# A change to a kernel

A Trainium2 kernel in Tile. Each change is traced through the code before it is run; then its result is given, and at the end why.

## The inputs

From the reference program:

~~~python
D_MODEL = 1024
BATCH = 1
SEQ = 1024
DEPTH = 1
MIX_WIDTH = D_MODEL
ATT_WIDTH = MIX_WIDTH // 2
GMLP_WIDTH = MIX_WIDTH - ATT_WIDTH
ATT_HEAD_DIM = 64
N_ATT_HEADS = ATT_WIDTH // ATT_HEAD_DIM
N_GMLP_GROUPS = 8
GMLP_GROUP_DIM = GMLP_WIDTH // N_GMLP_GROUPS
CHUNK = 128
Q_BLOCK = 128
D_FF = 2816
CONV_WIDTH = 3
EPS = 1e-6
Q_END = ATT_WIDTH
K_END = 2 * ATT_WIDTH
V_END = 3 * ATT_WIDTH
U_END = V_END + GMLP_WIDTH
G_END = U_END + GMLP_WIDTH
IN_COLS = G_END + N_ATT_HEADS
kernel_name = "fox_gmlp_convffn_hybrid"
_drawn_inputs = setup_inputs
def setup_inputs(seed: int = 0) -> dict:
    key = jax.random.key(seed)
    ks = jax.random.split(key, 16)
    f32 = jnp.float32
    x = jax.random.normal(ks[0], (BATCH, SEQ, D_MODEL), f32)
    norm_mix_g = 1.0 + 0.02 * jax.random.normal(ks[1], (DEPTH, D_MODEL), f32)
    w_in = jax.random.normal(ks[2], (DEPTH, D_MODEL, IN_COLS), f32) * D_MODEL ** -0.5
    b_forget = 2.0 + 0.5 * jax.random.normal(ks[3], (DEPTH, N_ATT_HEADS), f32)
    gmlp_norm_g = 1.0 + 0.02 * jax.random.normal(ks[4], (DEPTH, GMLP_WIDTH), f32)
    w_spatial = jax.random.normal(ks[5], (DEPTH, N_GMLP_GROUPS, CHUNK, CHUNK), f32) * CHUNK ** -0.5
    b_spatial = 1.0 + 0.1 * jax.random.normal(ks[6], (DEPTH, N_GMLP_GROUPS, CHUNK), f32)
    w_out = jax.random.normal(ks[7], (DEPTH, MIX_WIDTH, D_MODEL), f32) * MIX_WIDTH ** -0.5
    norm_ffn_g = 1.0 + 0.02 * jax.random.normal(ks[8], (DEPTH, D_MODEL), f32)
    w_up = jax.random.normal(ks[9], (DEPTH, D_MODEL, 2 * D_FF), f32) * D_MODEL ** -0.5
    conv_w = jax.random.normal(ks[10], (DEPTH, CONV_WIDTH, 2 * D_FF), f32) * CONV_WIDTH ** -0.5
    conv_b = 0.01 * jax.random.normal(ks[11], (DEPTH, 2 * D_FF), f32)
    w_down = jax.random.normal(ks[12], (DEPTH, D_FF, D_MODEL), f32) * D_FF ** -0.5
    norm_final_g = 1.0 + 0.02 * jax.random.normal(ks[13], (D_MODEL,), f32)
    return {"x": x, "norm_mix_g": norm_mix_g, "w_in": w_in, "b_forget": b_forget,
            "gmlp_norm_g": gmlp_norm_g, "w_spatial": w_spatial, "b_spatial": b_spatial,
            "w_out": w_out, "norm_ffn_g": norm_ffn_g, "w_up": w_up, "conv_w": conv_w,
            "conv_b": conv_b, "w_down": w_down, "norm_final_g": norm_final_g}
def setup_inputs(seed=0):
    import zlib
    import numpy as np
    out = dict(_drawn_inputs(seed))
    spreads = {}
    factors = {'norm_mix_g': 3.543,
     'gmlp_norm_g': 8.0,
     'norm_ffn_g': 4.552,
     'conv_b': 22.153,
     'norm_final_g': 7.537}
    for name, (base, spread) in spreads.items():
        noise = np.random.default_rng([zlib.crc32(name.encode()), seed]).standard_normal(out[name].shape)
        drawn = base * np.exp(spread * noise) if base else spread * noise
        out[name] = __import__('jax').numpy.asarray(drawn.astype(out[name].dtype))
    for name, factor in factors.items():
        out[name] = (out[name] * factor).astype(out[name].dtype)
    return out
~~~

## The kernel

This version passes the check below.

~~~python
from contextlib import ExitStack
import concourse.bass as bass
import concourse.tile as tile
from concourse import mybir
from concourse.masks import make_identity
from concourse._compat import with_exitstack
F32 = mybir.dt.float32
F32R = mybir.dt.float32r
BF16 = mybir.dt.bfloat16
AF = mybir.ActivationFunctionType
ALU = mybir.AluOpType
AX = mybir.AxisListType
P = 128
EPS = 1e-6
BIG = 3.0e38
NFF = 22
C_G1, C_G2, C_GF, C_BS, C_CW = 0, 8, 16, 24, 32
C_CB = C_CW + 44 * 3
C_N = C_CB + 44
@with_exitstack
def block_kernel(ctx: ExitStack, tc: tile.TileContext, xT, xtok, wtm, wqk, wf, cpk, bfv,
                 ggain, wsp, wout, wup, wdn, outT):
    nc = tc.nc
    act, dve, pool, pe, sp = nc.scalar, nc.vector, nc.gpsimd, nc.tensor, nc.sync
    cst = ctx.enter_context(tc.tile_pool(name="cst", bufs=1))
    sml = ctx.enter_context(tc.tile_pool(name="sml", bufs=8))
    big = ctx.enter_context(tc.tile_pool(name="big", bufs=1))
    drm = ctx.enter_context(tc.tile_pool(name="drm", bufs=1, space=bass.MemoryType.DRAM))
    psd = ctx.enter_context(tc.tile_pool(name="psd", bufs=2, space=bass.MemoryType.PSUM))
    psb = ctx.enter_context(tc.tile_pool(name="psb", bufs=4, space=bass.MemoryType.PSUM))
    uid = [0]
    def nm(s):
        uid[0] += 1
        return f"{s}_{uid[0]}"
    BUFS = {"x1": 4, "x2": 4, "t3": 1, "t2": 1, "t01": 1, "pt": 3, "V": 4, "H": 4, "G": 4, "A": 2,
            "whl": 2, "raw": 3}
    def sb(tag, shape, dt=F32):
        return big.tile(shape, dt, tag=tag, bufs=BUFS[tag], name=nm(tag))
    def bank():
        return psb.tile([P, 512], F32, tag="b", name=nm("pb"))
    def dbl():
        return psd.tile([P, 1024], F32, tag="d", name=nm("pd"))
    def f32(ap):
        return ap.bitcast(F32)
    cp = cst.tile([P, C_N], F32, name="cp")
    sp.dma_start(out=cp, in_=cpk)
    g1 = cp[:, C_G1:C_G1 + 8]
    g2 = cp[:, C_G2:C_G2 + 8]
    gf = cp[:, C_GF:C_GF + 8]
    bs = cp[:, C_BS:C_BS + 8]
    eps = cst.tile([P, 1], F32, name="eps")
    one = cst.tile([P, 1], F32, name="one")
    lim = cst.tile([P, 1], F32, name="lim")
    dve.memset(eps, EPS)
    dve.memset(one, 1.0)
    dve.memset(lim, BIG)
    ident = cst.tile([P, P], F32, name="ident")
    make_identity(nc, ident)
    identb = cst.tile([P, P], BF16, name="identb")
    dve.tensor_copy(identb, ident)
    maskb = cst.tile([P, P], BF16, name="maskb")
    pool.memset(maskb, 0.0)
    pool.affine_select(out=maskb, in_=maskb, pattern=[[-1, P]], compare_op=ALU.is_ge,
                       fill=BIG, base=0, channel_multiplier=1)
    ones = cst.tile([P, P], F32R, name="ones")
    pool.memset(f32(ones), 1.0)
    bf_sb = cst.tile([8, 1], F32, name="bf_sb")
    rstd1 = cst.tile([P, 8], F32, name="rstd1")
    ss1 = cst.tile([P, 8], F32, name="ss1")
    ncq = cst.tile([P, 8, 8], F32, name="ncq")
    qd = drm.tile([8, 2, 64, 1024], F32, name="qd")
    kd = drm.tile([8, 2, 64, 1024], F32, name="kd")
    rbd = drm.tile([8, P], F32, name="rbd")
    ncd = drm.tile([8, 1024], F32, name="ncd")
    XTAG = [("x1", "x1"), ("x1", "x1"), ("x2", "x2"), ("x2", "x2"), ("t3",), ("t2",), ("t01", "pt"), ("pt", "pt")]
    def xtile(k):
        if len(XTAG[k]) == 1:
            t = sb(XTAG[k][0], [P, 2, 1024], F32R)
            return t[:, 0, :], t[:, 1, :]
        return tuple(sb(g, [P, 1024], F32R) for g in XTAG[k])
    X = [None] * 8
    def load_x(k):
        xr = sb("raw", [P, 1024])
        X[k] = xtile(k)
        parts = [(0, 512), (512, 1024)] if k == 0 else [(0, 1024)]
        for a, b in parts:
            sp.dma_start(out=xr[:, a:b], in_=xT[k * P:(k + 1) * P, a:b])
        for a, b in parts:
            act.activation(X[k][0][:, a:b], xr[:, a:b], AF.Copy, scale=g1[:, k:k + 1])
            dve.scalar_tensor_tensor(out=X[k][1][:, a:b], in0=xr[:, a:b], scalar=g1[:, k:k + 1],
                                     in1=f32(X[k][0][:, a:b]), op0=ALU.mult, op1=ALU.subtract)
    def split_w(src, hl, hi_eng="act", lo_eng="dve"):
        h, l = hl
        if hi_eng == "act":
            act.copy(h, src)
        elif hi_eng == "pool":
            pool.tensor_copy(h, src)
        else:
            dve.tensor_copy(h, src)
        eng = dve if lo_eng == "dve" else pool
        eng.tensor_tensor(out=l, in0=src, in1=f32(h), op=ALU.subtract)
    def tm_block(bi, first, evac):
        d0, d1 = dbl(), dbl()
        banks = [bank() for _ in range(4)] + [d0[:, 0:512], d0[:, 512:1024],
                                              d1[:, 0:512], d1[:, 512:1024]]
        for kk in range(4):
            if first:
                load_x(2 * kk)
            wr = sb("raw", [P, 2, 512])
            whl = sb("whl", [P, 2, 2, 512], F32R)
            if first and kk == 0:
                for j in range(2):
                    sp.dma_start(out=wr[:, j, :], in_=wtm[bi, kk, :, j, :])
                    split_w(wr[:, j, :], (whl[:, 0, j, :], whl[:, 1, j, :]))
            else:
                sp.dma_start(out=wr, in_=wtm[bi, kk])
                split_w(wr, (whl[:, 0], whl[:, 1]))
            if first:
                load_x(2 * kk + 1)
            for j in range(2):
                k = 2 * kk + j
                for tt in range(8):
                    xs = slice(tt * P, (tt + 1) * P)
                    pe.matmul(banks[tt], X[k][0][:, xs], whl[:, 0, j, :], start=(k == 0), stop=False)
                    pe.matmul(banks[tt], X[k][0][:, xs], whl[:, 1, j, :], start=False, stop=False)
                    pe.matmul(banks[tt], X[k][1][:, xs], whl[:, 0, j, :], start=False, stop=(k == 7))
        for tt in range(8):
            evac(tt, banks[tt])
    def rstd_pass():
        for c in range(4):
            xa = sb("A", [P, 2, 1024])
            sp.dma_start(out=xa, in_=xtok[2 * c * P:(2 * c + 2) * P, :].rearrange("(j p) d -> p j d", p=P))
            for j in range(2):
                tt = 2 * c + j
                act.activation(xa[:, j, :], xa[:, j, :], AF.Square, accum_out=ss1[:, tt:tt + 1])
        act.activation(rstd1, ss1, AF.Sqrt, bias=eps[:, 0:1], scale=1.0 / 1024)
        dve.reciprocal(rstd1, rstd1)
    vgt = []
    def evac_vg(tt, ps):
        if tt % 4 == 0:
            vgt.append(sb("G", [P, 4, 512]))
        act.activation(vgt[tt // 4][:, tt % 4, :], ps, AF.Gelu_apprx_tanh, scale=rstd1[:, tt:tt + 1])
    ut = []
    def evac_u(tt, ps):
        if tt % 4 == 0:
            ut.append(sb("A", [P, 4, 512]))
        act.activation(ut[tt // 4][:, tt % 4, :], ps, AF.Gelu_apprx_tanh, scale=rstd1[:, tt:tt + 1])
    V = []
    def evac_v(tt, ps):
        if tt % 2 == 0:
            V.append(sb("V", [P, 2, 8, 2, 64], F32R))
        v = V[tt // 2]
        p3 = ps.rearrange("p (h d) -> p h d", h=8)
        act.activation(v[:, tt % 2, :, 0, :], p3, AF.Copy, scale=rstd1[:, tt:tt + 1])
        dve.scalar_tensor_tensor(out=v[:, tt % 2, :, 1, :], in0=p3, scalar=rstd1[:, tt:tt + 1],
                                 in1=f32(v[:, tt % 2, :, 0, :]), op0=ALU.mult, op1=ALU.subtract)
    pend = []
    tm_block(0, True, lambda tt, ps: pend.append((tt, ps)))
    rstd_pass()
    for tt, ps in pend:
        evac_vg(tt, ps)
    vgs = [None] * 4
    def gate_norm():
        gms = cst.tile([P, 64], F32, name="gms")
        gg = sb("raw", [P, 512])
        sp.dma_start(out=gg, in_=ggain.to_broadcast((P, 512)))
        for hf in range(2):
            sq = sb("G", [P, 4, 512])
            pool.tensor_tensor(out=sq, in0=vgt[hf], in1=vgt[hf], op=ALU.mult)
            dve.tensor_reduce(out=gms[:, hf * 32:(hf + 1) * 32],
                              in_=sq.rearrange("p t (g d) -> p (t g) d", d=64), axis=AX.X, op=ALU.add)
        act.activation(gms, gms, AF.Sqrt, bias=eps[:, 0:1], scale=1.0 / 64)
        dve.reciprocal(gms, gms)
        for c in range(4):
            vgs[c] = sb("H", [P, 2, 2, 8, 64], F32R)
        for hf in range(2):
            v3 = vgt[hf].rearrange("p t (g d) -> p (t g) d", d=64)
            dve.tensor_tensor(out=v3, in0=v3,
                              in1=gms[:, hf * 32:(hf + 1) * 32].unsqueeze(2).to_broadcast((P, 32, 64)),
                              op=ALU.mult)
            pool.tensor_tensor(out=vgt[hf], in0=vgt[hf], in1=gg.unsqueeze(1).to_broadcast((P, 4, 512)),
                               op=ALU.mult)
            for c in range(4):
                src = vgt[hf][:, :, c * P:(c + 1) * P].rearrange("p t (g d) -> p g t d", g=2)
                h = vgs[c][:, 0, :, hf * 4:hf * 4 + 4, :]
                l = vgs[c][:, 1, :, hf * 4:hf * 4 + 4, :]
                act.copy(h, src)
                dve.tensor_tensor(out=l, in0=src, in1=f32(h), op=ALU.subtract)
    gate_norm()
    tm_block(1, False, evac_u)
    rb = sb("G", [P, 1024])
    pst = bank()
    pe.transpose(pst[0:8, 0:P], rstd1, ident)
    rbt = sb("raw", [8, P])
    dve.tensor_copy(rbt, pst[0:8, 0:P])
    sp.dma_start(out=rbd, in_=rbt)
    sp.dma_start(out=rb, in_=rbd.rearrange("a b -> (a b)").unsqueeze(0).to_broadcast((P, 1024)))
    tm_block(2, False, evac_v)
    def forget():
        wf_sb = sb("raw", [P, 8, 8])
        sp.dma_start(out=wf_sb, in_=wf)
        sp.dma_start(out=bf_sb, in_=bfv)
        wf_hl = sb("raw", [P, 8, 64], F32R)
        pool.memset(f32(wf_hl), 0.0)
        dve.tensor_copy(wf_hl[:, :, 0:8], wf_sb)
        dve.tensor_tensor(out=wf_hl[:, :, 32:40], in0=wf_sb, in1=f32(wf_hl[:, :, 0:8]), op=ALU.subtract)
        z = sb("raw", [8, 1024])
        e = sb("raw", [8, 1024])
        for hf in range(2):
            ts_ = slice(hf * 512, hf * 512 + 512)
            ps = bank()
            for k in range(8):
                for s in range(2):
                    pe.matmul(ps[0:64, :], wf_hl[:, k, :], X[k][s][:, ts_], start=(k == 0 and s == 0),
                              stop=(k == 7 and s == 1))
            act.copy(z[:, ts_], ps[32:40, :])
            dve.tensor_tensor(out=z[:, ts_], in0=ps[0:8, :], in1=z[:, ts_], op=ALU.add)
        dve.tensor_tensor(out=z, in0=z, in1=rb[0:8, :], op=ALU.mult)
        dve.tensor_scalar(out=z, in0=z, scalar1=bf_sb[:, 0:1], scalar2=None, op0=ALU.add)
        dve.scalar_tensor_tensor(out=e, in0=z, scalar=-1.0, in1=z, op0=ALU.mult, op1=ALU.max)
        act.activation(e, e, AF.Exp, scale=-1.0)
        act.activation(e, e, AF.Ln, bias=one[0:8, 0:1])
        dve.tensor_scalar(out=z, in0=z, scalar1=-1.0, scalar2=0.0, op0=ALU.mult, op1=ALU.max)
        dve.tensor_tensor(out=z, in0=z, in1=e, op=ALU.add)
        dve.tensor_tensor_scan(out=e, data0=z, data1=z, initial=0.0, op0=ALU.add, op1=ALU.bypass)
        sp.dma_start(out=ncd, in_=e)
        ps = bank()
        for tt in range(8):
            pe.transpose(ps[:, tt * 8:(tt + 1) * 8], e[:, tt * P:(tt + 1) * P], ident[0:8, 0:8])
        dve.tensor_copy(ncq, ps[:, 0:64])
    forget()
    sgT = [None] * 4
    def spatial():
        wr = sb("raw", [P, 8, P])
        sp.dma_start(out=wr, in_=wsp)
        pool.affine_select(out=wr, in_=wr, pattern=[[0, 8], [1, P]], compare_op=ALU.is_ge,
                           fill=0.0, base=0, channel_multiplier=-1)
        ws = sb("whl", [P, 2, 8, P], F32R)
        split_w(wr, (ws[:, 0], ws[:, 1]))
        for g in range(8):
            c, j = g // 2, g % 2
            ps = bank()
            pe.matmul(ps, ws[:, 0, g, :], vgs[c][:, 0, j], start=True, stop=False)
            pe.matmul(ps, ws[:, 0, g, :], vgs[c][:, 1, j], start=False, stop=False)
            pe.matmul(ps, ws[:, 1, g, :], vgs[c][:, 0, j], start=False, stop=True)
            for hf in range(2):
                u3 = ut[hf][:, :, g * 64:(g + 1) * 64]
                dve.scalar_tensor_tensor(out=u3, in0=ps[:, hf * 256:(hf + 1) * 256].rearrange("p (t d) -> p t d", d=64),
                                         scalar=bs[:, g:g + 1], in1=u3, op0=ALU.add, op1=ALU.mult)
        for c in range(4):
            sgT[c] = sb("G", [P, 2, 1024], F32R)
            for hf in range(2):
                ps = bank()
                for t in range(4):
                    pe.transpose(ps[:, t * P:(t + 1) * P], ut[hf][:, t, c * P:(c + 1) * P], ident)
                o = slice(hf * 512, hf * 512 + 512)
                act.copy(sgT[c][:, 0, o], ps)
                dve.tensor_tensor(out=sgT[c][:, 1, o], in0=ps, in1=f32(sgT[c][:, 0, o]), op=ALU.subtract)
    def qk_proj(p):
        for w in range(2):
            wr = sb("raw", [P, 1024])
            sp.dma_start(out=wr, in_=wqk[2 * p + w])
            whl = sb("whl", [P, 2, 1024], F32R)
            split_w(wr, (whl[:, 0], whl[:, 1]))
            ps = dbl()
            for k in range(8):
                ks = slice(k * P, (k + 1) * P)
                for wi, xi in ((0, 0), (0, 1), (1, 0)):
                    for hf in range(2):
                        o = slice(hf * 512, hf * 512 + 512)
                        pe.matmul(ps[:, o], whl[:, wi, ks], X[k][xi][:, o], start=(k == 0 and wi == 0 and xi == 0),
                                  stop=(k == 7 and wi == 1))
            st = sb("H", [P, 2, 1024])
            dve.scalar_tensor_tensor(out=st[:, 1, :], in0=ps, scalar=(-0.125 if w == 0 else 1.0), in1=rb,
                                     op0=ALU.mult, op1=ALU.mult)
            act.copy(st[:, 0, :].bitcast(F32R), st[:, 1, :])
            pool.tensor_tensor(out=st[:, 1, :], in0=st[:, 1, :], in1=st[:, 0, :], op=ALU.subtract)
            dst = qd if w == 0 else kd
            for j in range(2):
                sp.dma_start(out=dst[2 * p + j].rearrange("s d t -> d s t"), in_=st[j * 64:(j + 1) * 64])
    qk_proj(0)
    spatial()
    for p in range(1, 4):
        qk_proj(p)
    attT = [None] * 4
    hT = [None] * 4
    TTAG = ["t01", "t01", "t2", "t3"]
    def att_head(h, order=(0, 1, 2, 3)):
        p, hh = h // 2, h % 2
        A, B = sb("x1", [P, 1024], F32R), sb("x1", [P, 1024], F32R)
        nck, B2 = sb("x2", [P, 1024]), sb("x2", [P, 1024], F32R)
        sp.dma_start(out=f32(A), in_=qd[h].rearrange("s d t -> (s d) t"))
        sp.dma_start(out=f32(B), in_=kd[h].rearrange("s d t -> (s d) t"))
        sp.dma_start(out=nck, in_=ncd[h:h + 1, :].to_broadcast((P, 1024)))
        sp.dma_start(out=f32(B2[0:64, :]), in_=kd[h, 1])
        sp.dma_start(out=f32(B2[64:128, :]), in_=kd[h, 0])
        if hh == 0:
            attT[p] = sb("A" if p < 2 else "G", [P, 2, 1024], F32R)
        po = None
        for i in order:
            w1, w2 = (2 * i + 1) * P, (2 * i + 2) * P
            tp = sb(TTAG[i], [P, w1 + w2])
            tj = (tp[:, 0:w1], tp[:, w1:w1 + w2])
            if i < 2:
                pd = dbl()
                pss = (pd[:, 0:512], pd[:, 512:1024])
            for jj in range(2):
                j = 2 * i + jj
                n = (j + 1) * P
                ps = pss[jj] if i < 2 else dbl()
                qs = slice(j * P, (j + 1) * P)
                t = tj[jj]
                pool.tensor_scalar(out=t, in0=nck[:, 0:n], scalar1=-1.0, scalar2=ncq[:, j, h:h + 1],
                                   op0=ALU.mult, op1=ALU.add)
                for c in range(0, n, 512):
                    e = min(n, c + 512)
                    last = e == n
                    pe.matmul(ps[:, c:e], A[:, qs], B[:, c:e], start=True, stop=False)
                    pe.matmul(ps[:, c:e], A[:, qs], B2[:, c:e], start=False, stop=not last)
                    if last:
                        pe.matmul(ps[:, n - P:n], identb, maskb, start=False, stop=True)
                mn = sml.tile([P, 1], F32, tag="mn", name=nm("mn"))
                rs = sml.tile([P, 1], F32, tag="rs", name=nm("rs"))
                dve.tensor_tensor_reduce(out=t, in0=ps[:, 0:n], in1=t, scale=1.0, scalar=lim[:, 0:1],
                                         op0=ALU.add, op1=ALU.min, accum_out=mn)
                act.activation(t, t, AF.Exp, bias=mn[:, 0:1], scale=-1.0, accum_out=rs)
                dve.reciprocal(rs, rs)
                pool.tensor_scalar(out=t, in0=t, scalar1=rs[:, 0:1], scalar2=1.0, op0=ALU.mult, op1=ALU.mult)
            if i % 2 == 0:
                po = bank()
            oc = (i % 2) * 256
            for k0 in range(0, 2 * i + 2, 2):
                pt = sb("pt", [P, 2, 512], F32R)
                ptr = bank()
                diag = k0 == 2 * i
                blocks = [(k0, 0, 0), (k0, 1, 128)] + ([(k0 + 1, 1, 256)] if diag else
                                                      [(k0 + 1, 0, 256), (k0 + 1, 1, 384)])
                w = 384 if diag else 512
                for k, jj, c in blocks:
                    pe.transpose(ptr[:, c:c + P], tj[jj][:, k * P:(k + 1) * P], ident)
                act.copy(pt[:, 0, 0:w], ptr[:, 0:w])
                dve.tensor_tensor(out=pt[:, 1, 0:w], in0=ptr[:, 0:w], in1=f32(pt[:, 0, 0:w]), op=ALU.subtract)
                for k in (k0, k0 + 1):
                    lhs = V[k // 2][:, k % 2, h, :, :].rearrange("p s d -> p (s d)")
                    half = k == 2 * i + 1
                    o = (k - k0) * 256
                    n = 128 if half else 256
                    oo = oc + (128 if half else 0)
                    for s in range(2):
                        pe.matmul(po[:, oo:oo + n], lhs, pt[:, s, o:o + n], start=(k == 0 and s == 0),
                                  stop=(s == 1 and half))
            if i % 2 == 1:
                hf = i // 2
                o = slice(hf * 512, hf * 512 + 512)
                r = slice(hh * 64, hh * 64 + 64)
                tm = sb("raw", [P, 512])
                act.copy(tm[r], po[64:128, :])
                dve.tensor_tensor(out=tm[r], in0=po[0:64, :], in1=tm[r], op=ALU.add)
                act.copy(attT[p][r, 0, o], tm[r])
                pool.tensor_tensor(out=attT[p][r, 1, o], in0=tm[r], in1=f32(attT[p][r, 0, o]), op=ALU.subtract)
    def sg_out(dp):
        wr = sb("raw", [P, 2, 512])
        sp.dma_start(out=wr, in_=wout[1, dp])
        whl = sb("whl", [P, 2, 2, 512], F32R)
        split_w(wr, (whl[:, 0], whl[:, 1]), "act", "pool")
        hT[dp] = sb("H", [P, 2, 1024])
        sp.dma_start(out=hT[dp], in_=xT[2 * dp * P:(2 * dp + 2) * P, :].rearrange("(j p) t -> p j t", p=P))
        for j in range(2):
            for hf in range(2):
                o = slice(hf * 512, hf * 512 + 512)
                ps = bank()
                for k in range(4):
                    ks = slice(k * P, (k + 1) * P)
                    pe.matmul(ps, whl[:, 0, j, ks], sgT[k][:, 0, o], start=(k == 0), stop=False)
                    pe.matmul(ps, whl[:, 0, j, ks], sgT[k][:, 1, o], start=False, stop=False)
                    pe.matmul(ps, whl[:, 1, j, ks], sgT[k][:, 0, o], start=False, stop=(k == 3))
                dve.tensor_tensor(out=hT[dp][:, j, o], in0=ps, in1=hT[dp][:, j, o], op=ALU.add)
    FILL = {}
    for h in range(8):
        att_head(h)
        if h == 3:
            for c in range(4):
                sg_out(c)
    xn = [None] * 8
    wo = []
    for dp in range(4):
        wr = sb("raw", [P, 2, 512])
        sp.dma_start(out=wr, in_=wout[0, dp])
        whl = sb("whl" if dp < 2 else "V", [P, 2, 2, 512], F32R)
        split_w(wr, (whl[:, 0], whl[:, 1]), "act", "pool")
        wo.append(whl)
    def row_rstd(acc, hl, rrow, n):
        act.copy(hl[0], acc)
        dve.tensor_tensor(out=hl[1], in0=acc, in1=f32(hl[0]), op=ALU.subtract)
        ps = bank()
        pe.matmul(ps[:, 0:n], ones, hl[0], start=True, stop=False)
        pe.matmul(ps[:, 0:n], ones, hl[1], start=False, stop=True)
        act.activation(rrow, ps[:, 0:n], AF.Sqrt, bias=eps[:, 0:1], scale=1.0 / 1024)
        dve.reciprocal(rrow, rrow)
    nt = sb("G", [P, 4, 512])
    nt2 = sb("G", [P, 4, 512], F32R)
    for hf in range(2):
        o = slice(hf * 512, hf * 512 + 512)
        acc = nt[:, hf, :]
        for D in range(8):
            dp, j = D // 2, D % 2
            ps = bank()
            for k in range(4):
                ks = slice(k * P, (k + 1) * P)
                pe.matmul(ps, wo[dp][:, 0, j, ks], attT[k][:, 0, o], start=(k == 0), stop=False)
                pe.matmul(ps, wo[dp][:, 0, j, ks], attT[k][:, 1, o], start=False, stop=False)
                pe.matmul(ps, wo[dp][:, 1, j, ks], attT[k][:, 0, o], start=False, stop=(k == 3))
            hv = hT[dp][:, j, o]
            dve.tensor_tensor(out=hv, in0=ps, in1=hv, op=ALU.add)
            if D == 0:
                act.activation(acc, hv, AF.Square)
            else:
                act.activation(nt[:, 2, :], hv, AF.Square)
                dve.tensor_tensor(out=acc, in0=acc, in1=nt[:, 2, :], op=ALU.add)
        rrow = nt[:, hf, :]
        row_rstd(acc, (nt2[:, 2 * hf, :], nt2[:, 2 * hf + 1, :]), rrow, 512)
        for D in range(8):
            if hf == 0:
                xn[D] = xtile(D)
            hv = hT[D // 2][:, D % 2, o]
            tmp = sb("raw", [P, 512])
            dve.scalar_tensor_tensor(out=tmp, in0=hv, scalar=g2[:, D:D + 1], in1=rrow, op0=ALU.mult, op1=ALU.mult)
            act.copy(xn[D][0][:, o], tmp)
            eng = dve if D % 2 else pool
            eng.tensor_tensor(out=xn[D][1][:, o], in0=tmp, in1=f32(xn[D][0][:, o]), op=ALU.subtract)
    acts = [None] * NFF
    wds = [None] * NFF
    def up(i):
        ca = sb("A", [P, 2, 1024])
        whls = []
        for s in range(2):
            wr = sb("raw", [P, 1024])
            sp.dma_start(out=wr, in_=wup[i, s])
            whl = sb("V", [P, 2, 1024], F32R)
            split_w(wr, (whl[:, 0], whl[:, 1]), "act", "pool")
            whls.append(whl)
        pss = [dbl(), dbl()]
        def mm(s, k, hf):
            ks = slice(k * P, (k + 1) * P)
            o = slice(hf * 512, hf * 512 + 512)
            for wi, xi in ((0, 0), (0, 1), (1, 0)):
                pe.matmul(pss[s][:, o], whls[s][:, wi, ks], xn[k][xi][:, o], start=(k == 0 and wi == 0 and xi == 0),
                          stop=(k == 7 and wi == 1))
        def conv(s):
            ps = pss[s]
            ch = s * NFF + i
            c = ca[:, s, :]
            w = [cp[:, C_CW + ch * 3 + t:C_CW + ch * 3 + t + 1] for t in range(3)]
            act.activation(c, ps, AF.Identity, bias=cp[:, C_CB + ch:C_CB + ch + 1], scale=w[2])
            dve.scalar_tensor_tensor(out=c[:, 1:1024], in0=ps[:, 0:1023], scalar=w[1], in1=c[:, 1:1024],
                                     op0=ALU.mult, op1=ALU.add)
            dve.scalar_tensor_tensor(out=c[:, 2:1024], in0=ps[:, 0:1022], scalar=w[0], in1=c[:, 2:1024],
                                     op0=ALU.mult, op1=ALU.add)
        if i == 0:
            for hf in range(2):
                for s in range(2):
                    for k in range(8):
                        mm(s, k, hf)
            conv(0)
            conv(1)
        else:
            for s in range(2):
                for k in range(8):
                    for hf in range(2):
                        mm(s, k, hf)
                conv(s)
        act.activation(ca[:, 1, :], ca[:, 1, :], AF.Silu)
        dve.tensor_tensor(out=ca[:, 0, :], in0=ca[:, 0, :], in1=ca[:, 1, :], op=ALU.mult)
        a = sb("G", [P, 2, 1024], F32R)
        acts[i] = a
        split_w(ca[:, 0, :], (a[:, 0, :], a[:, 1, :]))
        wr = sb("raw", [P, 1024])
        sp.dma_start(out=wr, in_=wdn[i * P:(i + 1) * P, :])
        whl = sb("whl", [P, 2, 1024], F32R)
        split_w(wr, (whl[:, 0], whl[:, 1]), "act", "pool")
        wds[i] = whl
    def down(i0, hfs=(0, 1), after=None):
        ffs = (i0, i0 + 1)
        order = [(D, hf) for D in range(8) for hf in hfs]
        for D, hf in order:
            o = slice(hf * 512, hf * 512 + 512)
            ds_ = slice(D * P, (D + 1) * P)
            ps = bank()
            n = 0
            for f in ffs:
                for wi, xi in ((0, 0), (0, 1), (1, 0)):
                    pe.matmul(ps, wds[f][:, wi, ds_], acts[f][:, xi, o], start=(n == 0), stop=(n == 5))
                    n += 1
            hv = hT[D // 2][:, D % 2, o]
            dve.tensor_tensor(out=hv, in0=ps, in1=hv, op=ALU.add)
            if after is not None:
                after(D, hf, hv)
    up(0)
    up(1)
    for g in range(NFF // 2):
        if g + 1 < NFF // 2:
            up(2 * g + 2)
        if g < NFF // 2 - 1:
            down(2 * g)
            up(2 * g + 3)
    nt = sb("V", [P, 4, 512])
    nt2 = sb("V", [P, 4, 512], F32R)
    for hf in range(2):
        o = slice(hf * 512, hf * 512 + 512)
        acc = nt[:, hf, :]
        def after(D, hf, hv):
            if D == 0:
                act.activation(acc, hv, AF.Square)
            else:
                act.activation(nt[:, 2, :], hv, AF.Square)
                dve.tensor_tensor(out=acc, in0=acc, in1=nt[:, 2, :], op=ALU.add)
        down(NFF - 2, (hf,), after)
        row_rstd(acc, (nt2[:, 2 * hf, :], nt2[:, 2 * hf + 1, :]), acc, 512)
        for D in range(8):
            hv = hT[D // 2][:, D % 2, o]
            dve.scalar_tensor_tensor(out=hv, in0=hv, scalar=gf[:, D:D + 1], in1=acc, op0=ALU.mult, op1=ALU.mult)
            sp.dma_start(out=outT[D * P:(D + 1) * P, o], in_=hv)
def layouts(inp):
    import numpy as np
    g = {n: np.asarray(a) for n, a in inp.items()}
    x = g["x"][0]
    w_in = g["w_in"][0]
    kp = w_in.reshape(8, P, 2568)
    tm = np.stack([kp[:, :, 2048:2560], kp[:, :, 1536:2048], kp[:, :, 1024:1536]])
    tm = tm.reshape(3, 4, 2, P, 512).transpose(0, 1, 3, 2, 4)
    qk = np.stack([kp[:, :, (b % 2) * 512 + (b // 2) * P:(b % 2) * 512 + (b // 2 + 1) * P] for b in range(8)])
    qk = qk.transpose(0, 2, 1, 3).reshape(8, P, 1024)
    wf = kp[:, :, 2560:2568].transpose(1, 0, 2)
    cw = g["conv_w"][0].reshape(3, 44, P).transpose(2, 1, 0).reshape(P, 132)
    cb = g["conv_b"][0].reshape(44, P).T
    col = lambda v: v.reshape(8, P).T
    cpk = np.concatenate([col(g["norm_mix_g"][0]), col(g["norm_ffn_g"][0]), col(g["norm_final_g"]),
                          g["b_spatial"][0].T, cw, cb], axis=1)
    wo = g["w_out"][0].reshape(2, 4, P, 4, 2, P).transpose(0, 3, 2, 4, 1, 5).reshape(2, 4, P, 2, 512)
    wu = g["w_up"][0].reshape(8, P, 2, NFF, P).transpose(3, 2, 1, 0, 4).reshape(NFF, 2, P, 1024)
    r = {"xT": x.T, "xtok": x, "wtm": tm, "wqk": qk, "wf": wf, "cpk": cpk,
         "bfv": g["b_forget"][0].reshape(8, 1), "ggain": g["gmlp_norm_g"][0].reshape(1, 512),
         "wsp": g["w_spatial"][0].transpose(2, 0, 1), "wout": wo, "wup": wu, "wdn": g["w_down"][0]}
    return {n: np.ascontiguousarray(a) for n, a in r.items()}
def kernel(**inputs):
    import numpy as np
    import concourse.bacc as bacc
    from concourse.bass_utils import run_bass_kernel_spmd
    arrays = layouts(inputs)
    nc = bacc.Bacc("TRN2", target_bir_lowering=False, num_devices=1)
    args = {n: nc.dram_tensor(n, a.shape, mybir.dt.from_np(a.dtype), kind="ExternalInput").ap()
            for n, a in arrays.items()}
    args["outT"] = nc.dram_tensor("outT", (1024, 1024), F32, kind="ExternalOutput").ap()
    with tile.TileContext(nc) as tc:
        block_kernel(tc, **args)
    r = run_bass_kernel_spmd(nc, [arrays], core_ids=[0])
    return np.ascontiguousarray(r.results[0]["outT"].T)[None]
~~~

## The check

Each version is built for the chip and then run in the instruction-level simulator with its race detector on. The run must end, and the outputs must be finite and agree with the reference within bounds. A version can fail by a data race, a semaphore race, a deadlock, NaN or inf, wrong values, a read of memory that it has not written, or a refusal by the build. The simulator fills memory that was never written with NaN and refuses most reads of bytes that still belong to an earlier tile. Tile gives a tile its slot at its first write; tiles of one tag take their slots in the order in which the code first writes them, while other ready work may be reordered; a deadlock over slots is found when the kernel is built. The race detector takes semaphore waits and drains, with what follows from them, as order. Queue order serves between TensorE's matmuls and transposes, except in the row-tile case below; on another engine it does not order a compute instruction's write after an earlier compute instruction's read, whatever the distance. It also counts as data races, when nothing orders them, two engines on one PSUM bank and 32-partition quadrant, reads included; two matmuls from different row tiles of one tiling mode into one bank and quadrant; and two Pool instructions in which different Q7 cores both read or both write the same 16 partitions, the cores being counted from each operand's start partition. A wait on an engine's compute instruction covers its earlier compute instructions. Most reads of SBUF or PSUM bytes last written under another tensor's name are refused, padding included.

## Change 1, to the kernel above

~~~diff
--- before.py
+++ after.py
@@ -23,7 +23,7 @@
     nc = tc.nc
     act, dve, pool, pe, sp = nc.scalar, nc.vector, nc.gpsimd, nc.tensor, nc.sync
     cst = ctx.enter_context(tc.tile_pool(name="cst", bufs=1))
-    sml = ctx.enter_context(tc.tile_pool(name="sml", bufs=8))
+    sml = ctx.enter_context(tc.tile_pool(name="sml", bufs=4))
     big = ctx.enter_context(tc.tile_pool(name="big", bufs=1))
     drm = ctx.enter_context(tc.tile_pool(name="drm", bufs=1, space=bass.MemoryType.DRAM))
     psd = ctx.enter_context(tc.tile_pool(name="psd", bufs=2, space=bass.MemoryType.PSUM))
@@ -32,7 +32,7 @@
     def nm(s):
         uid[0] += 1
         return f"{s}_{uid[0]}"
-    BUFS = {"x1": 4, "x2": 4, "t3": 1, "t2": 1, "t01": 1, "pt": 3, "V": 4, "H": 4, "G": 4, "A": 2,
+    BUFS = {"at": 3, "x1": 4, "x2": 4, "t3": 1, "t2": 1, "t01": 1, "pt": 3, "V": 4, "H": 4, "G": 4, "A": 2,
             "whl": 2, "raw": 3}
     def sb(tag, shape, dt=F32):
         return big.tile(shape, dt, tag=tag, bufs=BUFS[tag], name=nm(tag))
@@ -72,6 +72,8 @@
     kd = drm.tile([8, 2, 64, 1024], F32, name="kd")
     rbd = drm.tile([8, P], F32, name="rbd")
     ncd = drm.tile([8, 1024], F32, name="ncd")
+    hpd = drm.tile([4, P, 2, 1024], F32, name="hpd")
+    rsd = drm.tile([8, 8, P], F32, name="rsd")
     XTAG = [("x1", "x1"), ("x1", "x1"), ("x2", "x2"), ("x2", "x2"), ("t3",), ("t2",), ("t01", "pt"), ("pt", "pt")]
     def xtile(k):
         if len(XTAG[k]) == 1:
@@ -283,6 +285,7 @@
     for p in range(1, 4):
         qk_proj(p)
     attT = [None] * 4
+    attF = [None] * 4
     hT = [None] * 4
     TTAG = ["t01", "t01", "t2", "t3"]
     def att_head(h, order=(0, 1, 2, 3)):
@@ -295,7 +298,8 @@
         sp.dma_start(out=f32(B2[0:64, :]), in_=kd[h, 1])
         sp.dma_start(out=f32(B2[64:128, :]), in_=kd[h, 0])
         if hh == 0:
-            attT[p] = sb("A" if p < 2 else "G", [P, 2, 1024], F32R)
+            attF[p] = sb("H", [P, 2, 1024])
+        rs = sml.tile([P, 8], F32, tag="rs", name=nm("rs"))
         po = None
         for i in order:
             w1, w2 = (2 * i + 1) * P, (2 * i + 2) * P
@@ -320,12 +324,9 @@
                     if last:
                         pe.matmul(ps[:, n - P:n], identb, maskb, start=False, stop=True)
                 mn = sml.tile([P, 1], F32, tag="mn", name=nm("mn"))
-                rs = sml.tile([P, 1], F32, tag="rs", name=nm("rs"))
                 dve.tensor_tensor_reduce(out=t, in0=ps[:, 0:n], in1=t, scale=1.0, scalar=lim[:, 0:1],
                                          op0=ALU.add, op1=ALU.min, accum_out=mn)
-                act.activation(t, t, AF.Exp, bias=mn[:, 0:1], scale=-1.0, accum_out=rs)
-                dve.reciprocal(rs, rs)
-                pool.tensor_scalar(out=t, in0=t, scalar1=rs[:, 0:1], scalar2=1.0, op0=ALU.mult, op1=ALU.mult)
+                act.activation(t, t, AF.Exp, bias=mn[:, 0:1], scale=-1.0, accum_out=rs[:, j:j + 1])
             if i % 2 == 0:
                 po = bank()
             oc = (i % 2) * 256
@@ -353,18 +354,28 @@
                 hf = i // 2
                 o = slice(hf * 512, hf * 512 + 512)
                 r = slice(hh * 64, hh * 64 + 64)
-                tm = sb("raw", [P, 512])
-                act.copy(tm[r], po[64:128, :])
-                dve.tensor_tensor(out=tm[r], in0=po[0:64, :], in1=tm[r], op=ALU.add)
-                act.copy(attT[p][r, 0, o], tm[r])
-                pool.tensor_tensor(out=attT[p][r, 1, o], in0=tm[r], in1=f32(attT[p][r, 0, o]), op=ALU.subtract)
+                act.copy(attF[p][r, 0, o], po[64:128, :])
+                dve.tensor_tensor(out=attF[p][r, 0, o], in0=po[0:64, :], in1=attF[p][r, 0, o], op=ALU.add)
+        ptr = bank()
+        rt = sb("raw", [8, P])
+        pe.transpose(ptr[0:8, 0:P], rs, ident)
+        dve.reciprocal(rt, ptr[0:8, 0:P])
+        sp.dma_start(out=rsd[h], in_=rt)
+        sp.dma_start(out=attF[p][hh * 64:hh * 64 + 64, 1, :],
+                     in_=rsd[h].rearrange("a b -> (a b)").unsqueeze(0).to_broadcast((64, 1024)))
+        if hh == 1:
+            attT[p] = sb("A" if p < 2 else "G", [P, 2, 1024], F32R)
+            f = attF[p]
+            pool.tensor_tensor(out=f[:, 0, :], in0=f[:, 0, :], in1=f[:, 1, :], op=ALU.mult)
+            act.copy(attT[p][:, 0, :], f[:, 0, :])
+            pool.tensor_tensor(out=attT[p][:, 1, :], in0=f[:, 0, :], in1=f32(attT[p][:, 0, :]), op=ALU.subtract)
     def sg_out(dp):
         wr = sb("raw", [P, 2, 512])
         sp.dma_start(out=wr, in_=wout[1, dp])
         whl = sb("whl", [P, 2, 2, 512], F32R)
         split_w(wr, (whl[:, 0], whl[:, 1]), "act", "pool")
-        hT[dp] = sb("H", [P, 2, 1024])
-        sp.dma_start(out=hT[dp], in_=xT[2 * dp * P:(2 * dp + 2) * P, :].rearrange("(j p) t -> p j t", p=P))
+        hs = sb("H", [P, 2, 1024])
+        sp.dma_start(out=hs, in_=xT[2 * dp * P:(2 * dp + 2) * P, :].rearrange("(j p) t -> p j t", p=P))
         for j in range(2):
             for hf in range(2):
                 o = slice(hf * 512, hf * 512 + 512)
@@ -374,7 +385,8 @@
                     pe.matmul(ps, whl[:, 0, j, ks], sgT[k][:, 0, o], start=(k == 0), stop=False)
                     pe.matmul(ps, whl[:, 0, j, ks], sgT[k][:, 1, o], start=False, stop=False)
                     pe.matmul(ps, whl[:, 1, j, ks], sgT[k][:, 0, o], start=False, stop=(k == 3))
-                dve.tensor_tensor(out=hT[dp][:, j, o], in0=ps, in1=hT[dp][:, j, o], op=ALU.add)
+                dve.tensor_tensor(out=hs[:, j, o], in0=ps, in1=hs[:, j, o], op=ALU.add)
+        sp.dma_start(out=hpd[dp], in_=hs)
     FILL = {}
     for h in range(8):
         att_head(h)
@@ -389,6 +401,9 @@
         whl = sb("whl" if dp < 2 else "V", [P, 2, 2, 512], F32R)
         split_w(wr, (whl[:, 0], whl[:, 1]), "act", "pool")
         wo.append(whl)
+    for dp in range(4):
+        hT[dp] = sb("H", [P, 2, 1024])
+        sp.dma_start(out=hT[dp], in_=hpd[dp])
     def row_rstd(acc, hl, rrow, n):
         act.copy(hl[0], acc)
         dve.tensor_tensor(out=hl[1], in0=acc, in1=f32(hl[0]), op=ALU.subtract)
~~~

### Trace

1. The diff, in order.
- `sml` goes from 8 to 4 buffers (tags `mn`, `rs`).
- `BUFS` gains an `at` entry.
- DRAM tiles `hpd` [4,P,2,1024] and `rsd` [8,8,P] are added.
- `attF` is a new list. `attF[p]` is an `H` tile made at even heads, replacing the early `attT[p]`.
- `rs` becomes one [P,8] tile per head. Exp accumulates into column j, and the per-block reciprocal and Pool scale of `t` go.
- The evacuation of `po` writes `attF` instead of a `raw` tile `tm`.
- A head tail is added: transpose of `rs`, reciprocal into `rt`, DMA to `rsd`, and a broadcast DMA into `attF[p][..., 1, :]`. Odd heads multiply and split into `attT[p]`.
- `sg_out` uses a local `hs` and stores it in `hpd`. After the `wo` loop, four `hT` tiles are loaded from `hpd`.

2. Space. No `sb("at", ...)` call exists, so that entry allocates nothing. `attF`, `hs` and `hT` are 2*1024*4 = 8192 bytes per partition, as are `st` and `vgs` under `H`, so that tag does not grow. `rs` holds 4 slots of 32 bytes against 8 of 4, or with padding to 32 bytes half the former count. SBUF does not rise materially. The DRAM additions are 4 MiB and 32 KiB.

3. Are all columns of `rs` written before the transpose? In head 0, i=0 gives j=0,1; i=1 gives 2,3; i=2 gives 4,5; i=3 gives 6,7. `accum_out=rs[:, j:j+1]` covers each column on all 128 partitions. The form is that of `ss1[:, tt:tt + 1]`. A sum left in a never-written `rs` was already overwritten rather than added to, since the old tile had no memset. `pe.transpose(ptr[0:8, 0:P], rs, ident)` therefore reads 8 written columns.

4. Is the layout of the reciprocal right? Query t = j*128 + partition, and the sum sits at `rs[partition, j]`. After the transpose, row j and column partition hold it. `rsd[h]` flattened by `"a b -> (a b)"` puts it at j*128 + partition, which is t. For t=0 that is row 0, column 0; for t=517, row 4, column 5; for t=1023, row 7, column 127. `attF[p][r, 0, :]` has token t on its free axis, because `oc`, `oo` and `o` are unchanged: i=0,1 fill tokens 0..511 and i=2,3 fill 512..1023. The multiply pairs matching tokens.

5. Is late normalisation equal in value? Division by the row sum commutes with the sum over keys. `bias=mn`, `scale=-1.0` gives exp(mn - t) at most 1, so each sum lies between about 1 and 1024. Neither overflow nor a zero divisor arises. Both the hi and lo parts of `pt` scale alike, so relative accuracy is kept. Masked entries still give exp of a huge negative number, zero.

6. Does the removed Pool scale take an ordering with it? The chain on `t` was Pool write, DVE, ACT, Pool, PE. Now the transposes read what ACT wrote, and Tile tracks that read after write and emits the wait. Reuse of a `t01`, `t2` or `t3` slot waits for all accessors, the PE transposes included. That is sufficient.

7. Are the partitions and engines of the evacuation legal? For hh=1, `act.copy(attF[p][64:128, 0, o], po[64:128, :])` writes SBUF. Then DVE takes `po[0:64, :]` from PSUM and SBUF at 64: one PSUM input, one SBUF input. The same-quadrant warning concerns two SBUF inputs, so it is not touched. The ACT and DVE reads of the `po` bank are tied through the `attF` bytes that DVE reads, so the bank is not accessed by both at once.

8. The head tail. `ptr` is a `bank()` of 4. Its transpose needs only `rs` and `ident`. Its sole reader is `dve.reciprocal(rt, ptr[0:8, 0:P])`, reading written bytes and writing fp32 SBUF at [8,128]. `rt` is a `raw` slot, freed by the DMA to `rsd`. The `rsd[h]` read follows a write of the same DRAM tile. The Trainium skill page on DMA says one queue does not order the two; the completion wait comes from Tile's tracking of the DRAM tile, as with `rbd`. All 1024 values of `rsd[h]` are written first.

9. Are the bytes in `f` complete when Pool reads them? Row half 0 on partitions 0..63 comes from head 2p and on 64..127 from head 2p+1, both columns halves. Half 1 arrives from the two 64-partition broadcasts. All 128 x 2 x 1024 are written under the name `attF[p]`. The Pool multiply is in place with identical out and in0 positions. ACT then reads its result, and the Pool subtract waits for ACT. Every new Pool operand starts at partition 0 and spans 128, so core k keeps its own 16 partitions; the old subtract that started at 64 is gone. Operands are SBUF only, hence legal for Pool.

10. `H` slots, 4 in all. First writes run: last `st` tiles, `attF[0]`, `attF[1]`, `hs` 0..3, `attF[2]`, `attF[3]`, `hT` 0..3. `attF[1]` is freed by the Pool subtract in head 3, `attF[0]` in head 1. Each `hs` is freed by its DMA to `hpd`. `attF[2]` at head 4 needs one `hs` out, whose data come only from `sgT`, weights and `xT`. `hT[3]` needs `attF[2]` and `attF[3]` freed at most, both before it in code. No tile waits on a later one.

11. Do other tags close a cycle? `attT[0]` and `attT[1]` take the two `A` slots after `ut` is freed in `spatial`. `attT[2]`, first written in head 5, takes a `G` slot after `sg_out` has read `sgT`. `mn` with 4 slots frees on each Exp. `rs` with 4 slots frees on the transpose at each head's end, one live tile per head. `wo` tiles in `V` wait for head 7's matmuls, which precede them. None depends on later code.

12. `hpd` and `hT`. `hpd[dp]` is [P,2,1024], equal to `hs` and `hT[dp]`. The store reads `hs` after all four DVE adds (j, hf). The load follows the store of the same slice through tracked DRAM dependencies. The first use, `hT[dp][:, j, o]` in the projection, follows the load. The 4 loads cover dp 0..3.

13. Weighing. No fault was met. The riskiest new access is the Pool read of `f[:, 1, :]`, filled by DRAM round trips from two heads; the store and load through `rsd[h]` are tracked, and the two slices `hh * 64:hh * 64 + 64` cover all partitions before `if hh == 1`. The forecast is that the version passes.

Verdict before the run: it passes the check (chance of passing: 90 in 100).

### Result

The version passed the check.

## Why change 1 passed

A near version deadlocked:

~~~text
DeadlockException: Deadlock detected!
Tile H_372_2688 (needed by I-2757, InstTensorCopy from kernel.py::356) is waiting for a slot of tag 'H' of pool 'big' (bufs=4); all of that tag's slots are held by H_342_2432, H_349_2495, H_356_2558, H_363_2621.
Tile t2_485_3188 (needed by I-3190, InstTensorScalarPtr from kernel.py::316) is waiting for a slot of tag 't2' of pool 'big' (bufs=1); all of that tag's slots are held by t2_436_2971.
Tile t3_497_3245 (needed by I-3247, InstTensorScalarPtr from kernel.py::316) is waiting for a slot of tag 't3' of pool 'big' (bufs=1); all of that tag's slots are held by t3_448_3028.
[cut]
~~~

From that version to this one:

~~~diff
--- before.py
+++ after.py
@@ -73,4 +73,5 @@
     rbd = drm.tile([8, P], F32, name="rbd")
     ncd = drm.tile([8, 1024], F32, name="ncd")
+    hpd = drm.tile([4, P, 2, 1024], F32, name="hpd")
     rsd = drm.tile([8, 8, P], F32, name="rsd")
     XTAG = [("x1", "x1"), ("x1", "x1"), ("x2", "x2"), ("x2", "x2"), ("t3",), ("t2",), ("t01", "pt"), ("pt", "pt")]
@@ -374,6 +375,6 @@
         whl = sb("whl", [P, 2, 2, 512], F32R)
         split_w(wr, (whl[:, 0], whl[:, 1]), "act", "pool")
-        hT[dp] = sb("H", [P, 2, 1024])
-        sp.dma_start(out=hT[dp], in_=xT[2 * dp * P:(2 * dp + 2) * P, :].rearrange("(j p) t -> p j t", p=P))
+        hs = sb("H", [P, 2, 1024])
+        sp.dma_start(out=hs, in_=xT[2 * dp * P:(2 * dp + 2) * P, :].rearrange("(j p) t -> p j t", p=P))
         for j in range(2):
             for hf in range(2):
@@ -385,5 +386,6 @@
                     pe.matmul(ps, whl[:, 0, j, ks], sgT[k][:, 1, o], start=False, stop=False)
                     pe.matmul(ps, whl[:, 1, j, ks], sgT[k][:, 0, o], start=False, stop=(k == 3))
-                dve.tensor_tensor(out=hT[dp][:, j, o], in0=ps, in1=hT[dp][:, j, o], op=ALU.add)
+                dve.tensor_tensor(out=hs[:, j, o], in0=ps, in1=hs[:, j, o], op=ALU.add)
+        sp.dma_start(out=hpd[dp], in_=hs)
     FILL = {}
     for h in range(8):
@@ -400,4 +402,7 @@
         split_w(wr, (whl[:, 0], whl[:, 1]), "act", "pool")
         wo.append(whl)
+    for dp in range(4):
+        hT[dp] = sb("H", [P, 2, 1024])
+        sp.dma_start(out=hT[dp], in_=hpd[dp])
     def row_rstd(acc, hl, rrow, n):
         act.copy(hl[0], acc)
~~~

The riskiest place is tag `H`, with four slots. In `sg_out` the sums used to go into `hT[dp]`, which stays live until the last `sp.dma_start` from `hv` to `outT`. Four such tiles fill the tag after head 3, while `attF[2]` must still be first written in head 4.

Here `hs` ends with `sp.dma_start(out=hpd[dp], in_=hs)`. First writes run `attF[0]`, `attF[1]`, `hs` four times, `attF[2]`, `attF[3]`, `hT` four times. `attF[2]` needs one `hs` freed, and its store waits only on earlier work. `hT[2]` and `hT[3]` need `attF[2]` and `attF[3]` freed, by the Pool subtracts of heads 5 and 7.

The near version's message shows this: H_372_2688, needed by I-2757, an InstTensorCopy (likely `act.copy(attF[p][r, 0, o], po[64:128, :])` of head 4), waits while H_342_2432, H_349_2495, H_356_2558 and H_363_2621 hold all slots, likely the four `hT`. Their release lies behind attention. The `t2` and `t3` waits likely follow from that. The rule, that a slot is freed only after its tile's last accessor, comes from the message and the code.

The trace in hindsight. The forecast was right. Step 10 decided it, by ordering the `H` first writes and finding each `hs` "freed by its DMA to `hpd`"; step 12 added the reload. Recounted: an `H` tile is 8192 bytes per partition, `hpd` 4 MiB, `rsd` 32 KiB, and `rs` gets columns 0 to 7. Steps 8, 9 and 12 took Tile's tracking of DRAM tiles for `rsd` and `hpd` as given; the pass settles that for this build and the simulator. It also bears out step 11 on the `A`, `G` and `V` slots. A run on the chip is not run.

To carry over. When a change adds a tile to a tag that also holds tiles live to the kernel's end, list that tag's first writes in code order and check that each one's freed slot depends only on work that can finish before it; here a DRAM store and late reload did that.
